# A change to a kernel

A Trainium2 kernel in raw Bass. Each change is traced through the code before it is run; then its result is given, and at the end why.

## The inputs

From the reference program:

~~~python
D_MODEL = 1024
BATCH = 1
SEQ = 256
DEPTH = 2
MEM_LEN = 256
RNN_WIDTH = D_MODEL
RNN_BLOCKS = 4
RNN_BLOCK = RNN_WIDTH // RNN_BLOCKS
CONV_WIDTH = 4
LRU_C = 8.0
HEAD_DIM = 64
N_Q_HEADS = D_MODEL // HEAD_DIM
N_KV_HEADS = 2
GROUP = N_Q_HEADS // N_KV_HEADS
ATTN_WIDTH = N_Q_HEADS * HEAD_DIM
KV_WIDTH = N_KV_HEADS * HEAD_DIM
WINDOW = 128
BLOCK = 128
ROPE_THETA = 500000.0
ROT_DIM = HEAD_DIM // 4
IN_COLS = 2 * RNN_WIDTH + ATTN_WIDTH + 2 * KV_WIDTH + 2 * D_MODEL
CROSS_HEADS = 4
CROSS_HEAD_DIM = D_MODEL // CROSS_HEADS
CROSS_WIDTH = CROSS_HEADS * CROSS_HEAD_DIM
D_FF = -(-8 * D_MODEL // (3 * 256)) * 256
LN_EPS = 1e-5
DEEPNORM_ALPHA = (2 * DEPTH) ** 0.25
DEEPNORM_BETA = (8 * DEPTH) ** -0.25
NEG_INF = -1e30
DEPTH_2 = 1
GRID_W = 64
CTX_LEN = 256
MIX_W = D_MODEL
NA_HEADS = 8
NA_HEAD_DIM = 64
NA_W = NA_HEADS * NA_HEAD_DIM
NA_KH = 8
NA_KW = 16
SGU_GROUPS = 8
SGU_W = MIX_W - NA_W
SGU_GROUP_DIM = SGU_W // SGU_GROUPS
SGU_CHUNK = 128
N_GROUPS = 4
def setup_inputs(seed=0):
    out = dict(first_inputs(seed))
    for name, value in second_inputs(seed + 1).items():
        if name != "x":
            out[name + "_2"] = value
    return out
def setup_inputs(seed=0):
    import zlib
    import numpy as np
    out = dict(_drawn_inputs(seed))
    spreads = {}
    factors = {'conv_b': 6.834,
     'b_rg': 42.13,
     'b_ig': 28.933,
     'sinks': 8.0,
     'q_gain_2': 8.0,
     'k_gain_2': 8.0,
     'rpb_2': 8.0,
     'sgu_ln_2': 200.0,
     'sgu_b_2': 200.0,
     'out_gain_2': 70.4,
     'rg_b_2': 200.0,
     're_b_2': 200.0,
     'rg_w_2': 5.676,
     're_w_2': 6.408,
     'w1_2': 4.788,
     'w3_2': 4.336,
     'w2_2': 4.396}
    for name, (base, spread) in spreads.items():
        noise = np.random.default_rng([zlib.crc32(name.encode()), seed]).standard_normal(out[name].shape)
        drawn = base * np.exp(spread * noise) if base else spread * noise
        out[name] = __import__('jax').numpy.asarray(drawn.astype(out[name].dtype))
    for name, factor in factors.items():
        out[name] = (out[name] * factor).astype(out[name].dtype)
    return out
~~~

## The kernel

This version passes the check below. Parts that the changes do not touch are left out, as marked.

~~~python
from contextlib import ExitStack
import numpy as np
import concourse.bass as bass
from concourse import mybir
F = mybir.dt.float32
R = mybir.dt.float32r
ALU = mybir.AluOpType
ACT = mybir.ActivationFunctionType
AX = mybir.AxisListType
S = 256
D = 1024
DEPTH = 2
ALPHA = float((2 * DEPTH) ** 0.25)
LN_EPS = 1e-5
EPS = 1e-6
# ... lines 16 to 18 left out
NEG = -1e30
BY_PE = ((0, 1, 2), (3, 6))
BY_DVE = ((), (7, 8, 9, 4, 5, 10, 11))
RAW = 3
SPL = 3
WHOLE = ("w_rg", "w_ig")
def stream_plan(summed=None):
    plan = []
# ... lines 27 to 29 left out
    def mlp(a, a2, b, l, n, split, beside=()):
# ... lines 31 to 82 left out
NVEC = 112
class Queue:
    def __init__(self, sem):
        self.sem, self.n, self.items, self.seen = sem, 0, [], {}
    def wait(self, tokens):
        for t in tokens:
# ... lines 89 to 94 left out
            if self.seen.get(id(sem), 0) < value:
                self.seen[id(sem)] = value
                self.items.append(lambda e, sem=sem, value=value: e.wait_ge(sem, value))
    def put(self, fn, waits, inc=True):
# ... lines 99 to 106 left out
    def last(self):
        return (self.sem, self.n)
def build(nc, ins, outs):
    ctx = ExitStack()
    with ctx:
        def sb(name, shape, dt=F):
            return ctx.enter_context(nc.sbuf_tensor(name, shape, dt))
        def sem(name):
            return ctx.enter_context(nc.semaphore(name))
# ... lines 116 to 119 left out
        P0 = [sb(f"P0{k}", [128, 8, S], R) for k in "hl"]
        P1 = [sb(f"P1{k}", [128, 8, S], R) for k in "hl"]
# ... lines 122 to 127 left out
        vec = sb("vec", [128, 2 * NVEC + 66])
# ... lines 129 to 145 left out
        mid = [mid_room.enter_context(nc.sbuf_tensor("mid", [128, 14336 - 10240], F))]
        banks = [ctx.enter_context(nc.psum_tensor(f"bank{i}", [128, 512], F)) for i in range(8)]
        PE, AC, VE, GP = (Queue(sem(n)) for n in ("s_pe", "s_act", "s_dve", "s_pool"))
# ... lines 149 to 151 left out
        def arr(off, *shape):
            n = 1
            for x in shape:
                n *= x
            home, o = next((x, o) for x, o in ((end, 14336), (mid[0], 10240), (tail, 6144), (arena, 0)) if off >= o)
            v = home[:, off - o:off - o + n]
            if len(shape) == 2:
                v = v.rearrange("p (a b) -> p a b", a=shape[0])
            if len(shape) == 3:
                v = v.rearrange("p (a b c) -> p a b c", a=shape[0], b=shape[1])
            return v
# ... lines 163 to 167 left out
        def act(out, in_, func, *w, bias=0.0, scale=1.0, acc=None):
            if acc is None:
                return AC.put(lambda e: e.activation(out, in_, func, bias=bias, scale=scale), w)
            return AC.put(lambda e: e.activation(out, in_, func, bias=bias, scale=scale, accum_out=acc), w)
        def tt(out, a, b, op, *w):
            return VE.put(lambda e: e.tensor_tensor(out, a, b, op), w)
        def ts(out, a, s1, s2, op0, op1, *w):
            if s2 is None:
                return VE.put(lambda e: e.tensor_scalar(out, a, s1, None, op0), w)
            return VE.put(lambda e: e.tensor_scalar(out, a, s1, s2, op0, op1), w)
        def stt(out, a, s, b, op0, op1, *w):
            return VE.put(lambda e: e.scalar_tensor_tensor(out, a, s, b, op0, op1), w)
# ... lines 180 to 192 left out
        def load(dst, src, *w, s=None):
            q = sem(s)
            SP.wait(w)
            SP.items.append(lambda e: e.dma_start(dst, src).then_inc(q, 16))
            return (q, 16)
        def rows_of(ap, n, off=0):
            return bass.AP(ap.tensor, off, [[0, 128], [1, n]])
        def now():
            return [VE.last(), AC.last(), PE.last(), GP.last()]
        def f32(ap):
            return ap.bitcast(F)
        def mm3(out, x, w, start, stop, *waits, inc=False, skip=False):
            mm(out, x[0], w[0], start, False, *waits, skip=skip)
            mm(out, x[0], w[1], False, False, skip=skip)
            return mm(out, x[1], w[0], False, stop, inc=inc, skip=skip)
        def split(pair, src, *w, free=None, mul=None):
            hi, lo = pair
            a = act(hi, src, ACT.Copy, list(w), free, scale=1.0 if mul is None else mul)
            if mul is None:
                return tt(lo, src, f32(hi), ALU.subtract, a)
            return stt(lo, src, mul, f32(hi), ALU.mult, ALU.subtract, a)
        def part(pair, *ix):
            return [p[ix] for p in pair]
        summed = set()
        plan = stream_plan(summed)
        NU = len(plan)
        split_no, order = {}, []
        for n, u in enumerate(plan):
            if u[0] not in WHOLE and (u[0] != "w_ada_2" or n in summed):
                split_no[n] = len(order)
                order.append(n)
# ... lines 224 to 230 stand in the diff
        state = {"start": None, "half": 0, "slow": False, "dma": 0, "split": 0, "take": 0, "pace": 1, "n": 0, "hold": False}
        def here(n):
            return (s_raw[n % RAW], 16 * (n // RAW + 1))
        def emit_dma():
            while state["dma"] < NU:
                n = state["dma"]
                if n >= RAW and raw_free[n - RAW] is None:
# ... lines 238 to 242 left out
        def split_half():
            i = state["split"]
# ... lines 245 to 248 left out
            if n in summed:
                tok = modulate_half(n, f)
                state["half"] = 1 - f
                if f:
                    state["split"] += 1
                    raw_free[n] = tok
# ... lines 255 to 261 stand in the diff
                free = state["start"] if used[j] is None else spl_free[used[j]]
                used[j] = i
                slot_of[n] = (j, free)
            j, free = slot_of[n]
            c = slice(f * 1024, (f + 1) * 1024)
            tok = split([x[:, c] for x in slots[j]], raw[:, n % RAW, c], here(n), free=free)
            state["half"] = 1 - f
            if f:
                state["split"] += 1
                split_tok[n] = [split_tok[n], tok]
                raw_free[n] = tok
                emit_dma()
            else:
                split_tok[n] = tok
            return True
        def pump():
            while split_half():
                pass
        def feed(k):
            for _ in range(k):
                split_half()
# ... lines 283 to 293 left out
        def release(n, tok):
            if n in split_no:
                spl_free[split_no[n]] = tok
                if not state["slow"] and not state["hold"]:
                    pump()
            else:
                raw_free[n] = tok
                emit_dma()
# ... lines 302 to 312 left out
        bankfree = [[] for _ in range(8)]
# ... lines 314 to 320 left out
        c_vec = load(vec[:, :], ins["vecs"], s="d_vec")
# ... lines 322 to 326 left out
        c_sel = load(sel[:, :], ins["sel"], s="d_sel")
        c_pos = load(pos[:, :, :].rearrange("p a b -> p (a b)"), ins["pos"], s="d_pos")
        c_rw = load(rw[:, :, :], ins["rw"], s="d_rw")
        c_one = GP.put(lambda e: e.memset(allone[:, :], 1.0), [])
        c_mh = GP.put(lambda e: e.memset(mhalf[:, :], -0.5), [])
# ... lines 332 to 338 stand in the diff
                b = tb[(g // 4) % len(tb)]
                bank = banks[b]
                for j in range(4):
                    k = ks[g + j] - k0
                    p = tr(bank[:, j * 128:(j + 1) * 128], src[:, k * 128:(k + 1) * 128],
                           c_ident, list(w), bankfree[b], inc=(j == 3))
                ps = bank[:, :].rearrange("p (a b) -> p a b", a=4)
                k = ks[g]
                ix = (slice(None), slice(k, k + 4), slice(t * 128, (t + 1) * 128))
                if not isinstance(dst, list):
                    v = copy_by(g // 4, dst[ix], ps, p, free)
                    bankfree[b] = [v]
                    tok.append([v])
                elif scale is None:
                    v = split(part(dst, *ix), ps, p, free=free, mul=mul)
                    bankfree[b] = [v]
# ... lines 355 to 374 stand in the diff
            last = len(units) - 1
            for ui, i in ([(u, i) for i in range(len(srcs)) for u in range(last + 1)] if by_src else
                          [(u, i) for u in range(last + 1) for i in range(len(srcs))]):
                n, w, tok = units[ui]
                x, t, ready = srcs[i]
                b = bank_of(i)
                for kk in range(per):
                    k = ui * per + kk
                    m = mm3(banks[b][:, 0:cols], part(x, slice(None), k, slice(t * 128, (t + 1) * 128)),
                            part(w, slice(None), kk), k == 0, k == 7, tok,
                            ready[0] if k < 4 and len(ready) == 2 else ready,
# ... lines 386 to 398 stand in the diff
                    b = bank2[ct // 2]
                    out = banks[b][:, (ct % 2) * 256:(ct % 2) * 256 + 256]
                    for kk in range(4):
# ... lines 402 to 408 stand in the diff
                    if ct == 3:
                        release(n, m)
                    if ct % 2 == 1:
                        tick()
        def smv(off, n):
            return sm[:, off:off + n]
        L = {"lnb": None, "P1": None, "h": [[c_h[0]], [c_h[1]]]}
        def load_ln(l, which):
            return [load(lnb[:, i, :], rows_of(ins[f"ln{which}_{k}"], D, l * D), L["lnb"], s=f"d_{k}{l}{which}")
                    for i, k in enumerate("gb")]
        def ln_half(rs, t, n, bank, m):
            x = h[:, t, n * 512:(n + 1) * 512]
            r = stt(x, x, ALPHA, bank[:, :], ALU.mult, ALU.add, m, L["h"][t])
            st = sm[:, 32 + 12 * t:44 + 12 * t].rearrange("p (a b) -> p a b", a=2)
            a = VE.put(lambda e: e.bn_stats(st[:, n, :], x), [r])
            rs[(t, n)] = [r, a]
            if n == 1:
                o = 16 * t
                a = VE.put(lambda e: e.bn_aggr(smv(o, 2), st.rearrange("p a b -> p (a b)")), [rs[(t, 0)], rs[(t, 1)]])
                b = ts(smv(o + 2, 1), smv(o + 1, 1), LN_EPS, None, ALU.add, None, a)
                c = gtt(smv(o + 3, 1), smv(o + 2, 1), mhalf[:, 0:1], ALU.pow, b, c_mh)
                rs[t] = ts(h[:, t, :], h[:, t, :], smv(o, 1), smv(o + 3, 1), ALU.subtract, ALU.mult, c)
            return [r]
        def res_evac(rs, c):
            return lambda t, bank, m: ln_half(rs, t, c, bank, m)
        def ln_all(rs, done):
# ... lines 435 to 470 stand in the diff
        A = {"row": None}
        V2 = 2 * NVEC
        b_ada, ogain, qg, kg, sgb = (vec[:, V2 + a:V2 + b] for a, b in
                                     ((0, 48), (48, 56), (56, 57), (57, 58), (58, 66)))
# ... lines 475 to 497 stand in the diff
                    m = tr(banks[b2][:, 2 * j:2 * j + 2], row[:, j * 128:(j + 1) * 128], a, c_ident, bankfree[b2],
                           inc=(j == 3))
                A["row"] = m
                ps = banks[b2][:, 0:8].rearrange("p (a b) -> p a b", a=4)
                o = 4 * c if c < 4 else 32 + 4 * (c - 6)
                bb = b_ada[:, 4 * c:4 * c + 4]
                v = tt(cols[:, o:o + 4], ps[:, :, 0], bb, ALU.add, m, c_vec)
                if c < 4:
                    v = tt(cols[:, 16 + o:20 + o], ps[:, :, 1], bb, ALU.add, m)
                bankfree[b2] = [v]
                A[c] = v
                if c == 3:
                    o = cols[:, 0:32].rearrange("p (j c) -> p j c", j=2)[:, :, 8:16]
# ... lines 511 to 516 stand in the diff
            for kk in (2 * f, 2 * f + 1):
                k = r // 128 + kk
                w = raw[:, n % RAW, kk * 512:(kk + 1) * 512]
                o, f_ = sums(c), cs[:, 2 * k:2 * k + 1]
                if k == 0:
                    A["sum", c] = ts(o, w, f_, None, ALU.mult, None, here(n), c_cs, A["start", l])
                else:
                    A["sum", c] = stt(o, w, f_, o, ALU.mult, ALU.add, here(n), A["sum", c])
            return A["sum", c]
        def modulate_cols(b):
            for i, c in enumerate((7, 8, 9)):
                for q in range(4):
                    m = mm(banks[b][:, 4 * i + q:4 * i + q + 1], sums(c)[:, q * 128:(q + 1) * 128], allone[:, 0:1],
                           True, True, A["sum", c], c_one, bankfree[b], inc=(q == 3))
            v = tt(cols[:, 36:48], banks[b][:, 0:12], b_ada[:, 28:40], ALU.add, m, c_vec)
            bankfree[b] = [v]
            A["cols", 1] = ts(cols[:, 40:48], cols[:, 40:48], 1.0, None, ALU.add, None, v, A[6])
        def modulate_rows(dst, w, which, bs):
            for i, b in zip(which, bs):
# ... lines 536 to 543 left out
        A_GATE = 10240
        A_Q = 14336
        V_CW, V_CB, V_RG, V_IG, V_LAM = 0, 32, 40, 48, 56
        def softplus_setup():
            lam = [vec[:, l * NVEC + V_LAM:l * NVEC + V_LAM + 8] for l in range(2)]
            y, z, z2, p, q = (smv(100 + 16 * i, 16) for i in range(5))
            for l in range(2):
                s_ = slice(8 * l, 8 * l + 8)
# ... lines 552 to 554 left out
            v = ts(z, y, 2.0, None, ALU.add, None, a)
# ... lines 556 to 558 left out
            v = ts(p, z2, 1.0 / 19, 1.0 / 17, ALU.mult, ALU.add, v)
            for d in (15, 13, 11, 9, 7, 5, 3, 1):
                v = tt(p, p, z2, ALU.mult, v)
                v = ts(p, p, 1.0 / d, None, ALU.add, None, v)
            v = tt(p, p, z, ALU.mult, v)
            v = stt(p, p, 2.0, q, ALU.mult, ALU.add, v, m)
            a = ts(sp8[:, 0, :], p, 8.0, None, ALU.mult, None, v)
            b = ts(sp8[:, 1, :], p, -8.0, None, ALU.mult, None, v)
            return [a, b]
        def mem_setup():
            M = {}
            toks = []
            for t in range(2):
                tok, p = to_fm(ctm[:, t, :], t, range(8), memT, c_mem, tb=(5, 4))
                toks.append(tok)
# ... lines 574 to 579 stand in the diff
            qkv = arr(A_Q, 2, 1280)
            C = {}
            conv = [None] * 8
            def xr_evac(c):
                def evac(j, ps, m):
                    out = []
                    f0 = c * 4 + j * 2
                    def w(k, f):
                        return vec[:, vo + V_CW + k * 8 + f:vo + V_CW + k * 8 + f + 1]
                    for f in (f0, f0 + 1):
                        a = act(xc[:, f, :], ps[:, f - f0, :], ACT.Identity, m, phase, c_vec, scale=w(3, f),
                                bias=vec[:, vo + V_CB + f:vo + V_CB + f + 1])
                    for f in (f0, f0 + 1):
                        x, o, v = ps[:, f - f0, :], xc[:, f, :], a
                        for k in (2, 1, 0):
                            d = 3 - k
                            v = stt(o[:, d:256], x[:, 0:256 - d], w(k, f), o[:, d:256], ALU.mult, ALU.add, v, m)
                        conv[f] = v
                        out.append(v)
                    return out
                return evac
            def gr_evac(c):
                def evac(j, ps, m):
                    f = c * 4 + j * 2
                    C["gg"] = act(gg[:, f:f + 2, :], ps, ACT.Gelu_apprx_tanh, m, phase)
# ... lines 605 to 611 stand in the diff
                def evac(t, bank, m):
                    C["q"] = act(qkv[:, t, off:off + n], bank[:, 0:n], ACT.Copy, m, phase)
                    return [C["q"]]
                return evac
            src = [(P0, t, ready) for t in range(2)]
            for c in range(2):
                gemm_tm("w_in", src, lambda i, c=c: 2 * c + i, qkv_evac(c * 512, 512))
            if l == 0:
                side.append(mem_setup())
            gemm_tm("w_in", src, lambda i: i, qkv_evac(1024, 256), cols=256)
            finish_side()
            def rotate():
                k3 = qkv[:, :, 0:1152].rearrange("p t (n d) -> p t n d", d=64)
                for t in range(2):
                    x1, x2 = k3[:, t, :, 0:8], k3[:, t, :, 8:16]
                    c, s_ = (bcast_mid(rope[:, t, i, :], 18) for i in range(2))
                    tmp = [arr(A_GATE + 3072 + 144 * i, 18, 8) for i in range(4)]
                    a = tt(tmp[0], x1, c, ALU.mult, C["q"], c_rope, phase, C.get("rot"))
                    b = tt(tmp[1], x2, s_, ALU.mult, C.get("rot"))
                    a2 = tt(tmp[2], x2, c, ALU.mult, C.get("rot"))
                    b2 = tt(tmp[3], x1, s_, ALU.mult, C.get("rot"))
                    a = tt(x1, tmp[0], tmp[1], ALU.subtract, a, b, b2)
                    C["rot"] = tt(x2, tmp[2], tmp[3], ALU.add, a2, b2)
            def gates(name, dst, vb, key):
                n, w, tok = take(name, 8)
                for b4 in range(4):
# ... lines 638 to 642 left out
                    for ct in range(2):
                        f = 2 * b4 + ct
                        s_ = act(dst[:, f, :], banks[b][:, ct * 256:ct * 256 + 256], ACT.Sigmoid, m, phase,
                                 bias=vec[:, vo + vb + f:vo + vb + f + 1])
# ... lines 647 to 653 left out
            def recurrence():
                for f in range(8):
                    a1 = act(tn[:, f, :], ra[:, f, :], ACT.Tanh, C["r"], phase, c_sp,
                             scale=sp8[:, 0, 8 * l + f:8 * l + f + 1])
                    a2 = act(ra[:, f, :], ra[:, f, :], ACT.Exp, a1, scale=sp8[:, 1, 8 * l + f:8 * l + f + 1])
                    if f % 2:
                        s_ = slice(f - 1, f + 1)
# ... lines 661 to 664 left out
                for f in range(0, 8, 4):
                    s_ = slice(f, f + 4)
# ... lines 667 to 678 left out
            def gate_evac(which, c):
                def evac(t, bank, m):
                    C["sg"] = act(sg[:, which, t, c * 512:(c + 1) * 512], bank[:, :], ACT.Tanh, m, phase, C["rot"],
                                  scale=0.5)
# ... lines 683 to 695 left out
            def attention():
# ... lines 697 to 701 left out
                tok = []
# ... lines 703 to 724 left out
                def scores(i):
# ... lines 726 to 733 left out
                    ps = banks[b][:, :].rearrange("p (a b) -> p a b", a=nh)
                    s_ = Sb[i % 3].rearrange("p (a b) -> p a b", a=nh)
# ... lines 736 to 747 left out
                def turn(i):
                    s_ = Sb[i % 3]
# ... lines 750 to 793 left out
            def br_evac(which, c):
                def evac(t, bank, m):
# ... lines 796 to 803 left out
            src = [(P1, t, [C["yT"]]) for t in range(2)]
# ... lines 805 to 812 left out
            def k_evac(c):
                def evac(j, ps, m):
# ... lines 815 to 818 left out
            def v_evac(c):
                def evac(t, bank, m):
# ... lines 821 to 823 left out
            for c in range(2):
                gemm_fm("ckv_w", P0, mem, (2 * c, 2 * c + 1), k_evac(c))
            src = [(P0, t, [[m] for m in mem]) for t in range(2)]
            for c in range(2):
                gemm_tm("ckv_w", src, lambda i, c=c: 2 * c + i, v_evac(c))
            mfree = PE.last()
            finish_side()
            C["attn_end"] = now()
            src = [(P1, t, C["yfm"][t]) for t in range(2)]
            gemm_tm("w_br_attn", src, lambda i: i, br_evac(1, 0))
            def turn_merged(c):
                for t in range(2):
                    mfm[t] += to_fm(mg[:, t, :], t, range(4 * c, 4 * c + 4), P0, C[("mg", t, c)], free=mfree, mul=0.5,
                                    tb=(7 - t,))[0]
                    yield
            side.append(turn_merged(0))
            gemm_tm("w_br_attn", src, lambda i: 2 + i, br_evac(1, 1))
            finish_side()
            gb = load_ln(l, 1)
            rs = {}
# ... lines 844 to 860 stand in the diff
                    X[("q", f // 2)] = copy_by(j, qT[:, f:f + 2, :], ps, m, mend)
# ... lines 862 to 868 stand in the diff
                ptfree = [None, None]
                def scores(t, hp):
                    b = 6 + t
                    for j in range(2):
                        hd = 2 * hp + j
# ... lines 874 to 877 left out
                    ps = banks[b][:, :].rearrange("p (a b) -> p a b", a=2)
                    o = 4 * t + 2 * hp
                    v = red(mx[:, o:o + 2], ps, ALU.max, m)
                    v = ts(nm[:, o:o + 2], mx[:, o:o + 2], -0.0625, None, ALU.mult, None, v)
                    for j in range(2):
                        a = act(Pb[:, o + j, :], ps[:, j, :], ACT.Exp, v, mend, scale=0.0625,
                                bias=nm[:, o + j:o + j + 1], acc=den[:, o + j:o + j + 1])
# ... lines 885 to 899 left out
                def weigh(hd):
# ... lines 901 to 908 left out
                    ps = banks[b][:, :].rearrange("p (a b) -> p a b", a=2)
# ... lines 910 to 912 left out
                for hp in range(2):
                    for t in range(2):
                        scores(t, hp)
                        if t:
                            yield
                turn(0)
                turn(1)
                yield
                for hd in range(2, 6):
# ... lines 922 to 924 left out
                    if hd % 2:
                        yield
            at = attend()
            next(at)
            side.append(at)
            finish_side()
            gb = load_ln(l, 2)
            rs = {}
            oT = [[X[("o", hd)] for hd in range(2)], [X[("o", hd)] for hd in range(2, 4)]]
# ... lines 934 to 943 stand in the diff
            start = now()
            done = {}
            def turn_hidden(c):
                p = c % 2
                for t in range(2):
# ... lines 949 to 953 left out
                a = split(part(P1, slice(None), slice(2 * p, 2 * p + 2)),
                          banks[7][:, :].rearrange("p (a b) -> p a b", a=2), m, free=[start, done.get(("B", c - 2))])
                bankfree[7] = [a]
                done[("hT", c)] = a
            def up_chunk(c):
                units = [take(up, 4) for _ in range(2)]
                for ui, t in ((0, 0), (0, 1), (1, 0), (1, 1)):
                    b = 4 + (2 * c + t) % 3
                    n, w, tok = units[ui]
                    for kk in range(4):
                        k = ui * 4 + kk
                        m = mm3(banks[b][:, :], part(P0, slice(None), k, slice(t * 128, (t + 1) * 128)),
                                part(w, slice(None), kk), k == 0, k == 7, tok,
                                ready[t][0] if k < 4 else ready[t], bankfree[b] if k == 0 else None, inc=(kk == 3))
                    if ui == 0:
                        if t == 1 and c and ("tr", c - 1) not in done:
                            turn_hidden(c - 1)
                        if t == 1:
                            release(n, m)
# ... lines 973 to 975 left out
                    a = act(sb_[:, i, :], banks[b][:, 0:256], ACT.Silu, m, start, done.get(("hid", c - 2, t)))
                    if gate is None:
                        v = tt(hb[:, i, :], sb_[:, i, :], banks[b][:, 256:512], ALU.mult, a, done.get(("tr", c - 2)))
                    else:
                        v = stt(hb[:, i, :], sb_[:, i, :], gate(c, t), banks[b][:, 256:512], ALU.mult, ALU.mult,
                                a, done.get(("tr", c - 2)))
# ... lines 982 to 987 stand in the diff
                if ("tr", c - 1) not in done:
                    turn_hidden(c - 1)
                p = (c - 1) % 2
                n, w, tok = take(down, 2)
                for t in range(2):
                    for hf in range(2):
                        b = 2 * hf + t
                        for k in range(2):
                            m = mm3(banks[b][:, :], part(P1, slice(None), 2 * p + k, slice(t * 128, (t + 1) * 128)),
                                    part(w, slice(None), k, slice(hf * 512, (hf + 1) * 512)), c == 1 and k == 0,
                                    c == nch and k == 1, tok, done[("hT", c - 1)],
                                    bankfree[b] if c == 1 else None, inc=(k == 1))
# ... lines 1000 to 1008 stand in the diff
                up_chunk(c)
                if not paired and c:
                    down_chunk(c)
                if paired and c % 2:
                    down_chunk(c)
                    down_chunk(c + 1)
            if not paired:
                down_chunk(nch)
            L["P1"] = PE.last()
            return done
        sq = arr(4096, D)
# ... lines 1020 to 1022 left out
        ss, rs_ = smv(200, 8), smv(208, 8)
        Q = {"sq": None}
        def rms_rows(i, src, n, dst, *w):
            a = act(sq[:, 0:n], src, ACT.Square, list(w), Q["ph"], Q["sq"], acc=ss[:, i:i + 1])
            Q["sq"] = a
            v = ts(ss[:, i:i + 1], ss[:, i:i + 1], 1.0 / n, EPS, ALU.mult, ALU.add, a)
            g = gtt(rs_[:, i:i + 1], ss[:, i:i + 1], mhalf[:, 0:1], ALU.pow, v)
            return ts(dst, src, rs_[:, i:i + 1], None, ALU.mult, None, g, list(w), Q["ph"])
        hT = [to_fm(h[:, t, :], t, range(8), P0, c_h[t])[0] for t in range(2)]
        pump()
# ... lines 1033 to 1042 stand in the diff
                    for t in range(2):
                        cn.append(rms_rows(2 + t, ctxr[:, t, :], D, ctxr[:, t, :], c_ctx))
                        yield
                side.append(ctx_rows())
                c_ctxfm = []
                mid_room.close()
                cT += [mid_room.enter_context(nc.sbuf_tensor(f"cT{k}", [128, 8, S], R)) for k in "hl"]
                def ctx_fm():
                    yield
                    for t in range(2):
                        for g in range(2):
                            c_ctxfm.append(to_fm(ctxr[:, t, :], t, range(4 * g, 4 * g + 4), cT, cn[t], A["cols", 0],
                                                 scale=cols[:, 24:32], shift=cols[:, 16:24], tb=(7,),
                                                 free=C["attn_end"], tmp=arr(5120, 1024))[0])
                            yield
                            yield
                side.append(ctx_fm())
            gb = load_ln(l, 3)
            A["start", l] = now()
            done = mlp(NFC, "ffn_wi", "ffn_wo", tok, None)
            rs = {}
# ... lines 1064 to 1071 stand in the diff
        state["start"] = [L["P1"]]
        gab = lnb
        rb = smv(400, 20)
        c_rb = [load(smv(400, 4), rows_of(ins["rg_b"], 4), C["attn_end"], s="d_rb0"),
                load(smv(404, 16), rows_of(ins["re_b"], 16), C["attn_end"], s="d_rb1")]
        xs = arr(0, 2, D)
        Q["ph"] = ph
        ln_all(rs, done)
        xn, R_ = [], {}
        for t in range(2):
            x = h[:, t, :]
            v = tt(x, x, lnb[:, 0, :], ALU.mult, rs[t], gb)
            v = tt(x, x, lnb[:, 1, :], ALU.add, v)
            L["h"][t] = [v]
            L["lnb"] = v
            R_[t] = act(sq[:, :], x, ACT.Square, v, Q["sq"], acc=ss[:, t:t + 1])
            Q["sq"] = R_[t]
        feed(1)
# ... lines 1090 to 1104 left out
        Z = {}
        def rms_heads(i, bank, m, dst, gain, kcol):
            ps = bank[:, :].rearrange("p (a b) -> p a b", a=8)
# ... lines 1108 to 1130 left out
        def x_fm():
            for t in range(2):
                xT[t] += to_fm(xs[:, t, :], t, range(8), P0, xn[t], scale=cols[:, 8:16], shift=cols[:, 0:8],
                               free=ph, tb=(5, 4), tmp=arr(5120, 1024))[0]
                yield
# ... lines 1136 to 1139 left out
        def v2_evac(o):
            def evac(i, bank, m):
                Z["v"] = copy_by(i, vt[:, (i + o + 2) % 4, :], bank[:, :], m, ph, Z.get("v"))
                Z["vn"] = Z.get("vn", 0) + 1
                return [Z["v"]]
            return evac
# ... lines 1146 to 1152 stand in the diff
        bias = arr(A_GATE, 2, 8, 256)
        c_bias = load(bias, ins["bias"], cdone, s="d_bias")
        modulate_cols(2)
        for _ in x_fm():
            pass
        state["hold"] = False
        state["pace"] = 1
        xsrc = [(P0, t, xT[t]) for t in range(2)]
        gemm_tm("w_in_2", xsrc, lambda i: 2 + i, k2_evac(2), units=ku)
        gemm_tm("w_in_2", xsrc, lambda i: i, lambda i, bank, m: rms_heads(i, bank, m, qT, qg, i * 128))
        def vs_evac(i, bank, m):
            Z["vs", i] = act(vb[:, i, :], bank[:, :], ACT.Copy, m, cdone)
# ... lines 1165 to 1168 left out
        ph2 = now()
        Sb = [arr(512 * i, 512) for i in range(4)]
        PTb = [arr(2048 + 512 * i, 4, 128) for i in range(3)]
# ... lines 1172 to 1179 left out
        def attention2():
# ... lines 1181 to 1183 left out
            def scores(i):
# ... lines 1185 to 1189 left out
                s_ = Sb[i % 4]
# ... lines 1191 to 1250 left out
        def gate_stats(t):
# ... lines 1252 to 1254 left out
            b_ = ts(smv(o + 8, 1), smv(o + 7, 1), EPS, None, ALU.add, None, a)
# ... lines 1256 to 1271 left out
        def gate_u(t):
            m, free = Z["um", t]
# ... lines 1274 to 1287 left out
        yt, xfree = [[None, None], [None, None]], []
        def y_fm(t, g, b):
            yt[t][g] = to_fm(vb[:, t, :] if g else ona[:, t, :], t, range(4 * g, 4 * g + 4), P0,
                             Z["sg" if g else "na", t], scale=ogain, free=xfree[0], tmp=arr(A_GATE, 1024), tb=(b,), off=g,
                             k0=4 * g)[0][0]
# ... lines 1293 to 1313 left out
        def merge_evac(c):
            def evac(t, bank, m):
                s_ = slice(c * 512, (c + 1) * 512)
# ... lines 1317 to 1331 left out
        for t in range(2):
            fT.append(to_fm(xs[:, t, :], t, range(8), P0, xn_[t], scale=cols[:, 40:48], shift=cols[:, 32:40],
                            free=[yfree, A["cols", 1]], tmp=arr(A_GATE, 1024))[0])
# ... lines 1335 to 1359 left out
        bankfree[4] = [v]
# ... lines 1361 to 1400 left out
        for dst, pairs in ((0, ((tri, 0),)), (1, ((ones, 0), (tri, 1))), (2, ((ones, 0), (ones, 1)))):
# ... lines 1402 to 1406 left out
        bankfree[4] = [v, v1_]
        cnt, ends, begins, place = smv(96, 16), smv(112, 16), smv(128, 16), smv(144, 32)
        first, second = smv(176, 2), smv(178, 2)
        c_ = vcopy(cnt, banks[4][:, 32:48], m)
        bankfree[4] = [v, v1_, c_]
# ... lines 1412 to 1613 left out
        for q, (_, _, items) in zip(engines, saved):
# ... lines 1615 to 1643 left out
    plan = stream_plan()
# ... lines 1645 to 1655 left out
    cols = []
# ... lines 1657 to 1673 left out
    bias = np.full((8, S, S), NEG, f32)
# ... lines 1675 to 1708 left out
~~~

## The check

Each version is built for the chip and then run in the instruction-level simulator with its race detector on. The run must end, and the outputs must be finite and agree with the reference within bounds. A version can fail by a data race, a semaphore race, a deadlock, NaN or inf, wrong values, a read of memory that it has not written, or a refusal by the build. The simulator fills memory that was never written with NaN and refuses most reads of bytes that still belong to an earlier tile.

## Change 1, to the kernel above

~~~diff
--- before.py
+++ after.py
@@ -224,7 +224,7 @@
         slots = [(whs[:, i, :], wls[:, i, :]) for i in range(SPL)]
         slot_of = {}
         used = [None] * SPL
-        retired = set()
+        until = {SPL: [u[0] for u in plan].index("w1_2")}
         raw_free = [None] * NU
         spl_free = [None] * len(order)
         split_tok = {}
@@ -255,7 +255,7 @@
                     emit_dma()
                 return True
             if n not in slot_of:
-                ready_ = [j for j, x in enumerate(used) if j not in retired and (x is None or spl_free[x] is not None)]
+                ready_ = [j for j, x in enumerate(used) if n < until.get(j, NU) and (x is None or spl_free[x] is not None)]
                 if not ready_:
                     return False
                 j = min(ready_, key=lambda j: -1 if used[j] is None else used[j])
@@ -332,7 +332,7 @@
         def copy_by(i, out, in_, *w):
             return act(out, in_, ACT.Copy, *w) if i % 2 == 0 else vcopy(out, in_, *w)
         fm_tmp = [None, None]
-        def to_fm(src, t, ks, dst, *w, free=None, scale=None, shift=None, mul=None, tb=(7, 6), tmp=None, off=0, k0=0):
+        def to_fm(src, t, ks, dst, *w, free=None, scale=None, shift=None, mul=None, tb=(7, 6), tmp=None, off=0, k0=0, early=False):
             tok, todo = [], []
             for g in range(0, len(ks), 4):
                 i = (g // 4 + off) % 2
@@ -355,20 +355,26 @@
                     tok.append([v])
                 else:
                     q = tmp[:, i * 512:(i + 1) * 512].rearrange("p (a b) -> p a b", a=4)
+                    m = []
                     for j in range(4):
                         s_, b_ = scale[:, k + j:k + j + 1], (0.0 if shift is None else shift[:, k + j:k + j + 1])
-                        if i:
-                            m = ts(q[:, j, :], ps[:, j, :], s_, b_, ALU.mult, ALU.add, p, free, fm_tmp[i])
+                        if j < 2 or early:
+                            m.append(act(q[:, j, :], ps[:, j, :], ACT.Identity, p, free, fm_tmp[i], scale=s_, bias=b_))
                         else:
-                            m = act(q[:, j, :], ps[:, j, :], ACT.Identity, p, free, fm_tmp[i], scale=s_, bias=b_)
-                    bankfree[b] = [m]
-                    todo.append((i, ix, q, m))
-            for i, ix, q, m in todo:
-                v = split(part(dst, *ix), q, m, free=free)
-                fm_tmp[i] = v
-                tok.append([v])
+                            m.append(ts(q[:, j, :], ps[:, j, :], s_, b_, ALU.mult, ALU.add, p, free, fm_tmp[i]))
+                    bankfree[b] = m
+                    hi, lo = part(dst, *ix)
+                    todo.append((i, q, hi, lo, act(hi, q, ACT.Copy, m, free)))
+            def low(n):
+                i, q, hi, lo, a = todo[n]
+                fm_tmp[i] = tt(lo, q, f32(hi), ALU.subtract, a)
+                tok.append([fm_tmp[i]])
+            if early:
+                return tok, p, low
+            for n in range(len(todo)):
+                low(n)
             return tok, p
-        def gemm_tm(name, srcs, bank_of, evac, cols=512, by_src=False, units=None, keep=False, fine=False):
+        def gemm_tm(name, srcs, bank_of, evac, cols=512, by_src=False, units=None, keep=False, fine=False, mid=None):
             per = 2048 // cols
             if units is None:
                 units = [take(name, per) for _ in range(8 // per)]
@@ -386,13 +392,15 @@
                             bankfree[b] if k == 0 else None, inc=(kk == per - 1))
                     if fine and kk == 1:
                         tick()
+                    if mid and kk == 1 and ui == last and i == len(srcs) - 1:
+                        mid()
                 if ui == last:
                     bankfree[b] = evac(i, banks[b], m)
                 if i == len(srcs) - 1 and not keep:
                     release(n, m)
                 tick()
             return units
-        def gemm_fm(name, x, ready, bank2, evac):
+        def gemm_fm(name, x, ready, bank2, evac, by_unit=False):
             units = [take(name, 4) for _ in range(2)]
             for ui, (n, w, tok) in enumerate(units):
                 for ct in range(4):
@@ -402,7 +410,7 @@
                         k = ui * 4 + kk
                         m = mm3(out, part(w, slice(None), kk, slice(ct * 128, (ct + 1) * 128)),
                                 part(x, slice(None), k), k == 0 and ct % 2 == 0, k == 7,
-                                tok, ready, bankfree[b] if k == 0 else None, skip=True,
+                                tok, [r[ui] for r in ready] if by_unit else ready, bankfree[b] if k == 0 else None, skip=True,
                                 inc=(kk == 3 and ct % 2 == 1))
                     if ui == 1 and ct % 2 == 1:
                         bankfree[b] = evac(ct // 2, banks[b][:, :].rearrange("p (a b) -> p a b", a=2), m)
@@ -435,36 +443,31 @@
             p_ = {}
             for t in range(2):
                 st = sm[:, 32 + 12 * t:44 + 12 * t].rearrange("p (a b) -> p a b", a=2)
-                a = []
+                a, o = [], 16 * t
                 for n in range(2):
                     x = h[:, t, n * 512:(n + 1) * 512]
                     r = stt(x, x, ALPHA, banks[2 * n + t][:, :], ALU.mult, ALU.add, done[("acc", t, n)], L["h"][t])
                     bankfree[2 * n + t] = [r]
                     a.append(VE.put(lambda e, st=st, n=n, x=x: e.bn_stats(st[:, n, :], x), [r]))
-                o = 16 * t
+                    if t and not n:
+                        v = stt(smv(4, 1), smv(0, 1), -1.0, smv(3, 1), ALU.mult, ALU.mult, p_[0])
+                        x0 = h[:, 0, :]
+                        rs[0] = act(x0, x0, ACT.Identity, v, scale=smv(3, 1), bias=smv(4, 1))
                 a = VE.put(lambda e, o=o, st=st: e.bn_aggr(smv(o, 2), st.rearrange("p a b -> p (a b)")), [a])
                 b = ts(smv(o + 2, 1), smv(o + 1, 1), LN_EPS, None, ALU.add, None, a)
                 p_[t] = gtt(smv(o + 3, 1), smv(o + 2, 1), mhalf[:, 0:1], ALU.pow, b, c_mh)
-                if t:
-                    for u in range(2):
-                        o = 16 * u
-                        rs[u] = ts(h[:, u, :], h[:, u, :], smv(o, 1), smv(o + 3, 1), ALU.subtract, ALU.mult, p_[u])
-        def normalise(l, which, rs, gb, out, free, fm=True):
+            rs[1] = ts(h[:, 1, :], h[:, 1, :], smv(16, 1), smv(19, 1), ALU.subtract, ALU.mult, p_[1])
+        def norm_fm(l, which, t, rs, dst, free, early):
             vo = l * NVEC + 64 + 16 * (which - 1)
-            turned = [None, None]
-            out["t"] = []
-            for t in range(2 if fm else 0):
-                tok, turned[t] = to_fm(h[:, t, :], t, range(8), P0, rs[t], free=free, scale=vec[:, vo:vo + 8],
-                                       shift=vec[:, vo + 8:vo + 16], tmp=arr(5120 if which == 3 else A_Q, 1024))
-                out["t"].append(tok)
-                yield
+            return to_fm(h[:, t, :], t, range(8), dst, rs[t], free=free, scale=vec[:, vo:vo + 8],
+                         shift=vec[:, vo + 8:vo + 16], tmp=arr((4096 if which == 3 else A_Q) + 1024 * t, 1024), early=early)
+        def norm_rows(gb, rs, turned):
             for t in range(2):
                 x = h[:, t, :]
                 v = tt(x, x, lnb[:, 0, :], ALU.mult, rs[t], gb, turned[t])
                 v = tt(x, x, lnb[:, 1, :], ALU.add, v)
                 L["h"][t] = [v]
                 L["lnb"] = v
-                yield
         cs = smv(640, 16)
         c_cs = act(cs, cs, ACT.Silu, c_cond)
         cols = smv(560, 64)
@@ -475,23 +478,38 @@
         def sums(c):
             i = BY_DVE[1].index(c)
             return arr(2048 + 512 * i, 512) if i < 4 else arr(14336 + 512 * (i - 4), 512)
-        def modulate_pe(c, gen, b, b2):
-            next(gen)
+        def modulate_quarters(c, b):
             for ui in range(2):
                 n, w, tok = take("w_ada_2", 4)
                 for kk in range(4):
                     k = 4 * ui + kk
                     m = mm(banks[b][0:2, :], cs[:, 2 * k:2 * k + 2], w[:, kk, :], k == 0, k == 7, tok, c_cs,
-                           bankfree[b] if k == 0 else None, inc=(kk == 3))
-                release(n, m)
-                if ui == 0:
-                    next(gen)
+                           bankfree[b] if k == 0 else None, inc=(kk % 2 == 1))
+                    if kk == 3:
+                        release(n, m)
+                    if kk % 2:
+                        A["m"] = m
+                        yield
+        def norm_turn(l, which, rs, gb, dst, free, first, b, b2):
+            c = BY_PE[l][which - 1]
+            quarter = modulate_quarters(c, b)
+            next(quarter)
+            if first is None:
+                first = norm_fm(l, which, 0, rs, dst, free, False)
+                next(quarter)
+            else:
+                next(quarter)
+                first[2](0)
+                first[2](1)
+            second = norm_fm(l, which, 1, rs, dst, free, False)
+            for _ in quarter:
+                pass
+            m = A["m"]
             a = act(row[:, :], banks[b][0:2, :], ACT.Copy, m, A["row"])
             bankfree[b] = [a]
             state["hold"] = False
             pump()
-            for _ in gen:
-                pass
+            norm_rows(gb, rs, [first[1], second[1]])
             def turn():
                 yield
                 for j in range(4):
@@ -511,6 +529,7 @@
                     A["cols", 0] = ts(o, o, 1.0, None, ALU.add, None, [A[x] for x in range(4)])
                 yield
             side.append(turn())
+            return [first[0], second[0]]
         def modulate_half(n, f):
             c, r = plan[n][4][0][0] // 512, plan[n][2]
             l = 1
@@ -574,6 +593,7 @@
                 yield
             L["memT"], L["lnb"] = toks, p
         def mixer(l, ready, phase):
+            nonlocal P0, P1
             vo = l * NVEC
             xc, ra, gi, tn, gg = (arr(o, 8, 256) for o in (A_XC, A_RA, A_I, A_T, A_G))
             sg = arr(A_GATE, 2, 2, D)
@@ -605,7 +625,7 @@
                     return [C["gg"]]
                 return evac
             for c in range(2):
-                gemm_fm("w_in", P0, ready, (2 * c, 2 * c + 1), xr_evac(c))
+                gemm_fm("w_in", P0, ready, (2 * c, 2 * c + 1), xr_evac(c), by_unit=True)
             for c in range(2):
                 gemm_fm("w_in", P0, ready, (2 * c, 2 * c + 1), gr_evac(c))
             def qkv_evac(off, n):
@@ -844,17 +864,22 @@
             side.append(turn_merged(1))
             L["P1"] = PE.last()
             src = [(P0, t, mfm[t]) for t in range(2)]
+            free = L["P1"]
+            early = []
             gemm_tm("w_out", src, lambda i: i, res_evac(rs, 0))
             state["hold"] = True
-            gemm_tm("w_out", src, lambda i: 2 + i, res_evac(rs, 1), by_src=True)
-            return C, gb, rs
-        def cross(l, C, gb, rs):
+            gemm_tm("w_out", src, lambda i: 2 + i, res_evac(rs, 1), by_src=True,
+                    mid=lambda: early.append(norm_fm(l, 1, 0, rs, P1, free, True)))
+            P0, P1 = P1, P0
+            L["P1"] = PE.last()
+            return C, norm_turn(l, 1, rs, gb, P0, free, early[0], 4, 5)
+        def cross(l, C, xt):
             kT, v_tm = arr(6144, 8, 256), arr(8192, 2, D)
             qT, Pb = arr(0, 8, 256), arr(2048, 8, 256)
             PTb = [arr(4096 + 512 * i, 4, 128) for i in range(2)]
             X, N = {}, {}
             mend = C["attn_end"]
-            modulate_pe(BY_PE[l][0], normalise(l, 1, rs, gb, N, PE.last()), 4, 5)
+            N["t"] = xt
             def q_evac(c):
                 def evac(j, ps, m):
                     f = c * 4 + j * 2
@@ -862,7 +887,8 @@
                     return [X[("q", f // 2)]]
                 return evac
             for c in range(2):
-                gemm_fm("cq_w", P0, N["t"], (2 * c, 2 * c + 1), q_evac(c))
+                gemm_fm("cq_w", P0, N["t"], (2 * c, 2 * c + 1), q_evac(c), by_unit=True)
+            xfree = PE.last()
             den, mx, nm = smv(256, 8), smv(264, 8), smv(272, 8)
             def attend():
                 pt = {}
@@ -934,10 +960,11 @@
             src = [(P1, t, oT) for t in range(2)]
             gemm_tm("co_w", src, lambda i: i, res_evac(rs, 0))
             state["hold"] = True
-            gemm_tm("co_w", src, lambda i: 2 + i, res_evac(rs, 1), by_src=True)
+            early = []
+            gemm_tm("co_w", src, lambda i: 2 + i, res_evac(rs, 1), by_src=True,
+                    mid=lambda: early.append(norm_fm(l, 2, 0, rs, P0, xfree, True)))
             L["P1"] = PE.last()
-            modulate_pe(BY_PE[l][1], normalise(l, 2, rs, gb, N, PE.last()), 0, 1)
-            return N["t"]
+            return norm_turn(l, 2, rs, gb, P0, xfree, early[0], 0, 1)
         def mlp(nch, up, down, ready, gate, paired=False):
             hb = arr(0, 4, 256)
             sb_ = arr(1024, 4, 256)
@@ -982,6 +1009,8 @@
                     bankfree[b] = [v]
                     done[("hid", c, t)] = v
                     if t == 1:
+                        if c == nch - 1 and not paired:
+                            state["hold"] = True
                         release(n, m)
                     tick()
             def down_chunk(c):
@@ -1000,9 +1029,8 @@
                         done[("acc", t, hf)] = m
                     if t == 0 and c == nch - 1 and not paired:
                         turn_hidden(c)
+                        feed(2)
                 done[("B", c - 1)] = m
-                if c == nch and not paired:
-                    state["hold"] = True
                 release(n, m)
                 tick()
             for c in range(nch):
@@ -1033,10 +1061,10 @@
         c_sp = softplus_setup()
         c_rws = split((rwh[:, :, :], rwl[:, :, :]), rw[:, :, :], c_rw)
         for l in range(DEPTH):
-            C, gb, rs = mixer(l, hT, now())
+            C, tok = mixer(l, hT, now())
             if l == DEPTH - 1:
                 c_ctx = load(ctxr, ins["ctx"].rearrange("a (t p) d -> p (a t) d", p=128), C["attn_end"], s="d_ctx")
-            tok = cross(l, C, gb, rs)
+            tok = cross(l, C, tok)
             if l == DEPTH - 1:
                 Q["ph"] = now()
                 def ctx_rows():
@@ -1064,8 +1092,7 @@
             N = {}
             if l < DEPTH - 1:
                 ln_all(rs, done)
-                modulate_pe(BY_PE[l][2], normalise(l, 3, rs, gb, N, PE.last()), 4, 5)
-                hT = N["t"]
+                hT = norm_turn(l, 3, rs, gb, P0, PE.last(), None, 4, 5)
         ph = [L["P1"], c_ctxfm[-1], PE.last()]
         slots.append(tuple(p[:, :, :].rearrange("p a b -> p (a b)") for p in P1))
         used.append(None)
@@ -1146,7 +1173,6 @@
         state["pace"] = 10 ** 9
         ku = gemm_tm("w_in_2", csrc, lambda i: 4 + i, k2_evac(0), keep=True)
         vu = gemm_tm("w_in_2", csrc, lambda i: i, v2_evac(0), keep=True)
-        retired.add(3)
         cdone = PE.last()
         mid_room.close()
         mid[0] = mid_room.enter_context(nc.sbuf_tensor("mid2", [128, 14336 - 10240], F))
~~~

### Trace

1. The hunks, in order.
- `retired` becomes `until`: slot 3 (P1's storage) is refused from the first `w1_2` unit on; `retired.add(3)` goes.
- `to_fm` gains `early`. In the scale branch, chunks `j < 2` go to ScalarE and the others to VectorE, whatever `i` is. `bankfree[b]` becomes the list `m` of all four tokens. The `hi` copy is issued inside the loop and the `lo` subtract can be deferred through `low`.
- `gemm_tm` gains `mid`; `gemm_fm` gains `by_unit`.
- `ln_all` normalises row tile 0 on ScalarE through `smv(3)` and `smv(4)`.
- `normalise` splits into `norm_fm` and `norm_rows`; `tmp` is now per `t`, at 4096 or `A_Q` plus 1024·t.
- `modulate_pe` becomes `modulate_quarters` and `norm_turn`, on banks `b`, `b2`.
- `mixer` swaps P0 and P1; `cross` takes `xt` and records `xfree`.
- `mlp` moves `hold` and adds `feed(2)`.
- The main loop passes tokens.

2. The scale branch of `to_fm` before the change. With `i = (g // 4 + off) % 2`, all four chunks of a group went to one engine: `if i:` chose `ts`, otherwise `act`. Bank 7 (g = 0) was read by ScalarE alone and bank 6 (g = 4) by VectorE alone.

3. The same branch after the change, with `early=False`. Trace g = 0, `tb = (7, 6)`, so b = 7.
- Four `tr` write columns 0 to 511 of bank 7; `p` is the token of the fourth (`inc=(j == 3)`).
- `ps = bank[:, :].rearrange("p (a b) -> p a b", a=4)`, so `ps[:, j, :]` is columns 128·j to 128·j+127 of that one bank, on all 128 partitions.
- j = 0, 1: `act(q[:, j, :], ps[:, j, :], ACT.Identity, p, free, fm_tmp[i], ...)` on ScalarE.
- j = 2, 3: `ts(q[:, j, :], ps[:, j, :], s_, b_, ALU.mult, ALU.add, p, free, fm_tmp[i])` on VectorE.

Does anything order the VectorE reads after the ScalarE reads? The waits are the same three: `p`, `free`, `fm_tmp[i]`. The list `m` is only appended to inside the loop and is first used as a wait at `act(hi, q, ACT.Copy, m, free)` and in `bankfree[b]`. Both engines are released by the same TensorE increment and read bank 7 in all four quadrants. The Trainium skill, "PSUM — Partial Sum Buffer", states that two different engines on one bank and quadrant at once collide, read against read included and disjoint columns included, and that the guard is by bank, not by address. This is an unordered two-engine access to one bank.

4. Where it is first reached.
- The opening `to_fm(h..., P0, c_h[t])` and `mem_setup` pass no `scale` and do not enter the branch.
- In layer 0 the `mid` call `norm_fm(l, 1, 0, rs, P1, free, True)` has `early=True`: all four chunks go to ScalarE, one engine per bank, closed by `or early`.
- `norm_turn` then runs `second = norm_fm(l, which, 1, rs, dst, free, False)`. This is the first split call.

Could `fm_tmp[0]` order the pair there? It was just set by `first[2](0)` to a VectorE `tt`, issued before both sets of reads. Both wait on it, and it waits on the ScalarE `hi` copy of tile 0, which precedes the new `act` reads. It orders neither set against the other. `free` is a TensorE token from before `w_out`. The pair on bank 7 is unordered, and g = 4 repeats it on bank 6. The same holds in `cross`, in `which == 3` (both tiles), and in `ctx_fm`, `x_fm`, `y_fm` and `fT`.

5. The `mid` hook, for an earlier fault. `w_out` has `cols=512`, so `per = 4`, two units, `last = 1`. With `by_src=True` the order of (ui, i) is (0,0), (1,0), (0,1), (1,1). The evacuation at (1,0) is `ln_half(rs, 0, 1, ...)`, which sets `rs[0]`. `mid` fires at (1,1), kk = 1, so `rs[0]` exists and the transposes wait on it. They target banks 7 and 6 while the open group is in bank 3, so no written-bits of that group are cleared. Can TensorE hang on them? `rs[0]` depends on the bank 2 token from (1,0), already issued with its increment; no cycle. The `hi` write into P1 waits on `free = L["P1"]`, taken after the `w_br_attn` matmuls that read P1, which closes that overwrite.

6. `tmp` placement. Tile 0 uses 14336 to 15359 and tile 1 uses 15360 to 16383, both inside the 2560 elements of `qkv` at `A_Q`. Tile 0's deferred `low` reads its own `q`, which tile 1 no longer overwrites. In `cross`, the early call rewrites tile 0's `q` after waiting on `fm_tmp[i]`, the later VectorE token of tile 1 from the previous call. That is a higher value of the VectorE semaphore than tile 0's `low`, so it covers that read. Whether `mg` or `sg` overlap this range is in lines left out.

7. The P0/P1 swap. After `P0, P1 = P1, P0`, `L["P1"] = PE.last()` covers the `w_out` reads of the buffer now named P1. The lambda in `mid` runs before the swap and writes old P1, which `norm_turn` then receives as P0: same bytes. In `cross`, `xfree` follows the last `cq_w` matmul that reads P0, and both writes into P0 wait on it. The writers of `oT` into P1 are left out. Two layers give two swaps, so the names are restored before `slots.append`.

8. `by_unit`. `ready[t]` is a list of two group tokens; unit 0 covers k = 0 to 3 and waits on group 0, unit 1 on group 1. In `norm_turn`, `first[0]` is filled by the two `low` calls before the return, in order 0, 1. Each `lo` token follows its `hi` through `a`. Both halves are covered.

9. `modulate_quarters` yields four times. The first `next` issues kk = 0, 1 into bank 4; `release(n, m)` comes at kk = 3 with an incrementing `m`. Transposes between quarters use banks 7 and 6, not 4 or 0. `A["m"]` is the k = 7 token when the `row` copy reads it.

10. `ln_all`. `smv(4, 1)` is written by the new `stt` after `p_[0]`, which follows the mean through `a` and `b`; the `act` waits on `v`. The value is x·rstd − mean·rstd, the same normalisation. The statistics of tile 1 sit at 16 to 19 and 44 to 55, clear of index 4.

11. `until`, `hold`, `feed(2)`. Slot 3 stays eligible past the place of the removed `retired.add(3)`, up to `w1_2`. Who else writes P1 in that span, and whether `take` splits while `hold` is set, is in lines left out. These places come after step 4 in any case.

12. Weighing. Steps 5 and 8 to 10 close on printed lines, steps 6 and 7 leave doubts on left-out lines, and step 11 cannot be decided but lies later. The fault of steps 3 and 4 is structural: ScalarE and VectorE read one PSUM bank with no semaphore between them, on every schedule, first at `second = norm_fm(...)` in layer 0's `mixer`. Byte ranges are disjoint, so values alone might survive in simulation, but the check counts a bank conflict as a data race. The forecast is a PSUM bank conflict on bank 7.

Verdict before the run: it fails with a data race (chance of passing: 7 in 100).

### Result

The version failed with a data race.

~~~text
PsumBankConflict: PSUM bank conflict (core 0): DVE READ(bank7) and the earlier Activation READ(bank7) both use PSUM bank 7, partitions 0-31, and nothing orders them: the earlier instruction is Activation instruction #228 and engine DVE is only synchronized with Activation instructions through #227.
Prior Instruction I-1316 : ACT Activation wait:S[s_dve]>=293 out=[dt.float32@end_set+1024:[[2560, 128], [1, 128]]] in=[dt.float32@bank7_set:[[512, 128], [1, 128]], dt.float32@vec_set+72:[[290, 128], [1, 1]], dt.float32@vec_set+64:[[290, 128], [1, 1]], 0] func=ActivationFunctionType.Identity  update:S[s_act]++1
Current Instruction I-4804 : DVE TensorScalarPtr wait:S[s_dve]>=293 out=[dt.float32@end_set+1280:[[2560, 128], [1, 128]]] in=[dt.float32@bank7_set+256:[[512, 128], [1, 128]], dt.float32@vec_set+66:[[290, 128], [1, 1]], dt.float32@vec_set+74:[[290, 128], [1, 1]]] op0=AluOpType.mult reverse0=False op1=AluOpType.add reverse1=False apply_transpose=False is_tensor_scalar_addr=False is_scalar_tensor_tensor=False is_tensor_tensor_scan=False negate_second_output=False  update:S[s_dve]++1
~~~

## Trying a fix

Steps 3 and 4 already found this fault. Activation #228, I-1316, is the j = 1 `act` and I-4804 the j = 2 `ts`; both wait only for s_dve at 293 on bank 7. The `ts` must also wait for both `act` reads; that keeps the split and mends every scaled call.

~~~diff
--- before.py
+++ after.py
@@ -362,5 +362,5 @@
                             m.append(act(q[:, j, :], ps[:, j, :], ACT.Identity, p, free, fm_tmp[i], scale=s_, bias=b_))
                         else:
-                            m.append(ts(q[:, j, :], ps[:, j, :], s_, b_, ALU.mult, ALU.add, p, free, fm_tmp[i]))
+                            m.append(ts(q[:, j, :], ps[:, j, :], s_, b_, ALU.mult, ALU.add, p, free, fm_tmp[i], m[:2]))
                     bankfree[b] = m
                     hi, lo = part(dst, *ix)
~~~

When j is 2 or 3, `m[:2]` holds exactly the two ScalarE tokens, so VectorE reads the bank after both. Those reads wait only on work already queued, so no cycle arises, and `bankfree[b]` still carries all four tokens to the next transposes. No storage or semaphore is added. The remaining risk is a second fault hidden so far, most likely around the moved `hold` or slot 3's longer life in P1, which has other users in left-out lines. Chance of passing: 75 in 100.

The patched version passed the check.

The run confirms that with `m[:2]` in the waits of the `ts` the program passes; the patched version was not run on a chip. Two readings are false. The first is "I-1316, is the j = 1 `act`". Its input starts at `bank7_set` with scale `vec_set+64`, so it is j = 0. The second is "both wait only for s_dve at 293": that is the wait printed on the two instructions, but the code also passes `p`, the token of the fourth transpose, to both. The patch cures the fault and keeps the split, but gives up both engines reading one bank at once.

## Why change 1 failed

The deciding rule is in the Trainium skill, "PSUM — Partial Sum Buffer": two engines on one bank and quadrant collide, reads and disjoint columns included. The earlier kernel was protected by `if i:`, which gave each bank of a call one reading engine. On a chip (not run), overlapping reads would raise `PSUM_COLLISION` and mostly return wrong data, by the same page.

The trace in hindsight. Step 3 decided it by listing identical waits for the `act` and `ts` reads of bank 7, and step 4 named the right call. One remark in step 6 is false: it places `sg` in lines left out, but the diff prints `sg = arr(A_GATE, 2, 2, D)`, elements 10240 to 14335, which ends just before `A_Q`, so `sg` does not overlap.

Steps 6, 7 and 11 left doubts on left-out lines: overlap with `mg`, the writers of `oT`, slot 3 and `hold`. The patched version keeps those lines and adds one wait, so the simulator found no fault there; that settles nothing about the chip. No second fault showed.

To carry over. When a change divides the evacuation of a PSUM tile between ScalarE and VectorE, check whether the pieces lie in one bank and quadrant. Disjoint columns and a shared wait on the producer do not order the two readers.
